# A change to a kernel

A Trainium2 kernel in raw Bass. Each change is traced through the code before it is run; then its result is given, and at the end why.

## The inputs

From the reference program:

~~~python
D_MODEL = 1024
BATCH = 1
SEQ = 1024
DEPTH = 1
DEC_BATCH = 8
DEC_SEQ = 8
PAST_LEN = 4096
PAGE_SIZE = 128
MLA_HEADS = 8
NOPE_DIM = 64
ROPE_DIM = 32
V_DIM = 64
Q_LORA = 384
KV_LORA = 256
MLA_WIDTH = MLA_HEADS * V_DIM
MLA_SCALE = (NOPE_DIM + ROPE_DIM) ** -0.5
ROPE_THETA = 10000.0
Q_BLOCK = 128
CONV_DIM = D_MODEL // 2
CONV_WIDTH = 3
MEM_LEN = 256
X_HEADS = 4
X_HEAD_DIM = 128
X_WIDTH = X_HEADS * X_HEAD_DIM
X_SCALE = X_HEAD_DIM ** -0.5
N_BRANCH = 3
NORM_EPS = 1e-6
DEEPNORM_ALPHA = (2 * DEPTH) ** 0.25
DEEPNORM_BETA = (8 * DEPTH) ** -0.25
NEG_INF = -1e30
SPLIT_SIZES = (Q_LORA, KV_LORA, ROPE_DIM, MLA_WIDTH,
               CONV_DIM, CONV_DIM, CONV_DIM, CONV_DIM,
               X_WIDTH, X_WIDTH, N_BRANCH * D_MODEL)
IN_COLS = int(sum(SPLIT_SIZES))
SPLIT_POINTS = tuple(int(v) for v in np.cumsum(SPLIT_SIZES)[:-1])
kernel_name = "hybrid_mla_shortconv_memxattn_step"
~~~

The reference program's inputs, by name, type and shape:

~~~text
x_prompt: float32 [1, 1024, 1024]
x_sample: float32 [8, 8, 1024]
mem_prompt: float32 [1, 256, 1024]
cache_ckv: float32 [1, 320, 128, 256]
cache_kr: float32 [1, 320, 128, 32]
cache_conv: float32 [1, 8, 2, 512]
cache_mem_k: float32 [1, 8, 256, 4, 128]
cache_mem_v: float32 [1, 8, 256, 4, 128]
page_table: int32 [8, 32]
w_in: float32 [1, 1024, 7328]
q_norm_g: float32 [1, 384]
kv_norm_g: float32 [1, 256]
w_uq: float32 [1, 384, 768]
w_uk: float32 [1, 256, 8, 64]
w_uv: float32 [1, 256, 8, 64]
conv_w: float32 [1, 3, 512]
w_mk: float32 [1, 1024, 512]
w_mv: float32 [1, 1024, 512]
w_p_mla: float32 [1, 512, 1024]
w_p_conv: float32 [1, 512, 1024]
w_p_x: float32 [1, 512, 1024]
w_o: float32 [1, 1024, 1024]
ln_g: float32 [1, 1024]
ln_b: float32 [1, 1024]
~~~

## The kernel

This version passes the check below. Parts that the changes do not touch are left out, as marked.

~~~python
from contextlib import ExitStack
import numpy as np
import concourse.bass as bass
from concourse import mybir
F32 = mybir.dt.float32
F32R = mybir.dt.float32r
I32 = mybir.dt.int32
ALU = mybir.AluOpType
ACT = mybir.ActivationFunctionType
AX = mybir.AxisListType.X
P = 128
BANK = 512
TOP = 229344
D = 1024
KT = D // P
# ... lines 16 to 20 left out
NT = NPT + 1
PAST, PAGE = 4096, 128
NPAGES = PAST // PAGE
H, NOPE, ROPE, VD = 8, 64, 32, 64
QK = NOPE + ROPE
HALF = ROPE // 2
QL, KVL = 384, 256
QT, CT = QL // P, KVL // P
MLAW, CONVD, XH, XD = H * VD, D // 2, 4, 128
XW = XH * XD
LAT = QL + KVL + ROPE
MLA_SCALE = float(QK) ** -0.5
X_SCALE = float(XD) ** -0.5
# ... lines 34 to 51 left out
def rows(i):
    return P if i < NPT else NS
def f32(ap):
    return ap.bitcast(F32)
class Map:
    def __init__(self, nc, at):
        self.nc, self.at = nc, at
    def __call__(self, name, shape, dt=F32):
        n = 4
        for s in shape[1:]:
            n *= s
        t = self.nc.alloc_sbuf_tensor_at(name, shape, dt, offset=self.at)
        self.at += (n + 31) // 32 * 32
        return t
def project_latents(nc, ps, a, k, at):
    m = Map(nc, k["low"])
    xs, junk = m("p1_xs", [P, 2, D]), m("p1_junk", [P, QL])
# ... lines 69 to 81 left out
    whl, wll = m("p1_whl", [P, KT, LAT], F32R), m("p1_wll", [P, KT, LAT], F32R)
    whq, wlq = m("p1_whq", [P, KT, XW], F32R), m("p1_wlq", [P, KT, XW], F32R)
    k["w_end"] = m.at
    def halves(u):
        return (whl, wll, u) if u < KT else (whq, wlq, u - KT)
# ... lines 87 to 96 left out
    krt, krs = m("p2_krt", [P, NT, ROPE]), m("p2_krs", [P, NT, ROPE])
    k["kr"] = m("p2_kr", [P, NT, ROPE])
# ... lines 99 to 111 left out
    with ExitStack() as c:
        sem = lambda n: k["sem"]("p1_" + n)
        x_stored = sem("x_stored")
# ... lines 115 to 122 stand in the diff
        wh_done, wl_done = sem("wh_done"), sem("wl_done")
        lat_done, squared, kept = sem("lat_done"), sem("squared"), sem("kept")
        qx_done, qx_kept, zeroed = sem("qx_done"), sem("qx_kept"), sem("zeroed")
# ... lines 126 to 129 left out
        def _(sp):
            sp.dma_start(k["ident"][:, :], a["ident"]).then_inc(consts, 16)
            def w_dma(u):
                if u >= RAW:
                    sp.wait_ge(wl_done, u - RAW + 1)
                    if u - RAW < KT:
                        sp.wait_ge(wl2_done, u - RAW + 1)
                src = w_in[u % KT * P:(u % KT + 1) * P]
                src = src[:, 0:LAT] if u < KT else src[:, C_QX:C_QX + XW]
                sp.dma_start(wr[:, u % RAW, 0:width(u)], src).then_inc(w_got[u % RAW], 16)
# ... lines 140 to 146 left out
            def b_store(n):
# ... lines 148 to 150 left out
                sp.wait_ge((xh_done, xl_done)[part], tiles)
                src = (xh, xl)[part][:, kh * KH:(kh + 1) * KH, (2 * pp + th) * PW:(2 * pp + th + 1) * PW]
                sp.dma_start(k["x_kept"][(B11, B21, B22)[blk]][part][:, :, pp * PW:(pp + 1) * PW], f32(src)
                             ).then_inc(x_stored, 16)
            def x_dma(i):
# ... lines 156 to 167 stand in the diff
                if i < 6:
                    w_dma(KT + 2 * i - 4)
                    w_dma(KT + 2 * i - 3)
# ... lines 171 to 179 left out
            sp.dma_start(gq[:, :], a["q_norm_g"][0].rearrange("(t p) -> p t", p=P),
                         allow_slow_non_contiguous=True).then_inc(got, 16)
            sp.dma_start(gkv[:, :], a["kv_norm_g"].broadcast_to([P, KVL])).then_inc(got, 16)
            sp.wait_ge(wl_done, NW)
            sp.dma_start(k["cos"][:, :, :], a["cos"]).then_inc(got, 16)
            sp.dma_start(k["sin"][:, :, :], a["sin"]).then_inc(got, 16)
            sp.dma_start(k["causal"][:, :], a["causal"]).then_inc(got, 16)
# ... lines 187 to 193 left out
                t_store(n)
            sp.wait_ge(x_stored, 16 * 12)
            for z in range(4, SETS):
# ... lines 197 to 221 stand in the diff
                    for n, (x, w) in enumerate(((xh, whl), (xh, wll), (xl, whl))):
# ... lines 223 to 233 stand in the diff
            pe.wait_ge(xl_done, NT)
            pe.wait_ge(wh_done, NW)
            pe.wait_ge(wl_done, NW)
            for h in range(XH):
                for n, (t0, tn) in enumerate(PIECES):
# ... lines 239 to 242 left out
                    for t in range(KT):
                        for j, (w, x) in enumerate(((whq, xh), (whq, xl), (wlq, xh))):
# ... lines 245 to 248 left out
        def _(act):
            def x_hi(i):
                r = rows(i)
                act.wait_ge(turned, i + 1)
                src = ps[:, 2 * (i % 2):2 * (i % 2) + 2, :].rearrange("p b (j w) -> p (b j) w", w=P)
                nc.scalar.activation(xh[:, :, i * P:i * P + r], src[:, :, 0:r], ACT.Copy).then_inc(xh_done, 1)
            def w_hi(u):
                hi, _, t = halves(u)
                act.wait_ge(w_got[u % RAW], 16 * (u // RAW + 1))
                nc.scalar.activation(hi[:, t, :], wr[:, u % RAW, 0:width(u)], ACT.Copy).then_inc(wh_done, 1)
            def squares(i):
                r = rows(i)
                act.wait_ge(kept, i + 1)
                if i:
                    act.wait_ge(squared, 2 * i)
                nc.scalar.activation(junk[0:r, :], k["tok"][0:r, i, 0:QL], ACT.Square,
                                     accum_out=k["ssq"][0:r, i, 0:1]).then_inc(squared, 1)
                act.wait_ge(squared, 2 * i + 1)
# ... lines 267 to 280 stand in the diff
                    w_hi(KT + 2 * i + 1)
                squares(i)
            act.wait_ge(mean, 1)
            nc.scalar.activation(rt[:, :, :], ms[:, :, :], ACT.Sqrt).then_inc(root, 1)
            act.wait_ge(lat_done, NT)
# ... lines 286 to 288 left out
            for h in range(XH):
                for n, (t0, tn) in enumerate(PIECES):
# ... lines 291 to 297 left out
                    if pn < tn:
                        last = nc.scalar.activation(k["qx_s"][:, h, :], ps[:, g % 4, pn:tn], ACT.Copy, scale=X_SCALE)
# ... lines 300 to 305 stand in the diff
                dve.tensor_tensor(wll[:, t, CUT:LAT], wr[:, t % RAW, CUT:LAT], f32(whl[:, t, CUT:LAT]), ALU.subtract
                                  ).then_inc(wl2_done, 1)
            def x_lo(i):
                r = rows(i)
                dve.wait_ge(xh_done, i + 1)
                src = ps[:, 2 * (i % 2):2 * (i % 2) + 2, :].rearrange("p b (j w) -> p (b j) w", w=P)
                tok = slice(i * P, i * P + r)
                dve.tensor_tensor(xl[:, :, tok], src[:, :, 0:r], f32(xh[:, :, tok]), ALU.subtract).then_inc(xl_done, 1)
            def make(n):
                z, again = t_set(n)
                kt, pp, cols = t_place(n)
                dve.wait_ge(xl_done, NT if pp else 5)
# ... lines 318 to 324 left out
                dve.tensor_tensor(f[:, :, :].rearrange("p (k h) w -> p k h w", k=2), by_block(xh), by_block(xl), ALU.add
# ... lines 326 to 328 left out
                dve.wait_ge(t_step, 4 * n + 2)
                dve.tensor_tensor(f[:, 3, :], f[:, 3, :], f[:, 0, :], ALU.subtract).then_inc(t_step, 1)
# ... lines 331 to 347 stand in the diff
                        make(n)
            dve.wait_ge(squared, 2 * NT)
            for j, n in ((0, QL), (1, KVL)):
                last = dve.tensor_scalar(ms[:, :, j:j + 1], k["ssq"][:, :, j:j + 1], 1.0 / n, EPS, ALU.mult, ALU.add)
# ... lines 352 to 355 left out
            dve.wait_ge(got, 80)
            for i in range(NT):
                r = rows(i)
                dve.tensor_scalar(tok[0:r, i, 0:QL], tok[0:r, i, 0:QL], rstd[0:r, i, 0:1], None, ALU.mult)
                dve.scalar_tensor_tensor(out=tok[0:r, i, QL:QL + KVL], in0=tok[0:r, i, QL:QL + KVL],
                                         scalar=rstd[0:r, i, 1:2], in1=gkv[0:r, :], op0=ALU.mult,
                                         op1=ALU.mult).then_inc(normed, 1)
# ... lines 363 to 366 left out
            for t in range(QT):
                dve.tensor_scalar(uq[:, t, :], uq[:, t, :], gq[:, t:t + 1], None, ALU.mult).then_inc(uq_step, 1)
# ... lines 369 to 378 left out
            for tt, r in ((slice(0, NPT), P), (slice(NPT, NT), NS)):
                dve.tensor_tensor(krt[0:r, tt], raw[0:r, tt], k["cos"][0:r, tt], ALU.mult)
                dve.tensor_tensor(krs[0:r, tt, 0:HALF], raw[0:r, tt, HALF:ROPE], k["sin"][0:r, tt, 0:HALF], ALU.mult)
                dve.tensor_tensor(krs[0:r, tt, HALF:ROPE], raw[0:r, tt, 0:HALF], k["sin"][0:r, tt, HALF:ROPE],
                                  ALU.mult).then_inc(kr_step, 1)
            dve.wait_ge(kr_step, 2)
            dve.tensor_tensor(kr[:, 0:NPT], krt[:, 0:NPT], krs[:, 0:NPT], ALU.add)
            dve.tensor_tensor(kr[0:NS, NPT], krt[0:NS, NPT], krs[0:NS, NPT], ALU.add)
# ... lines 387 to 391 left out
        def _(pool):
# ... lines 393 to 398 left out
            pool.wait_ge(lat_done, NT)
# ... lines 400 to 403 left out
def key_ends(k, u):
    cols = slice(u // 4 * BANK, (u // 4 + 1) * BANK)
    _, _, kh, kl = k["split"]
# ... lines 407 to 409 left out
def keys_product(pe, ps, k, u):
    tokens = slice(u // 4 * BANK, (u // 4 + 1) * BANK)
# ... lines 412 to 420 left out
def make_qkv(nc, ps, a, k, at, block):
# ... lines 422 to 425 left out
    t1, t2 = m("p2_t1", [P, H, ROPE]), m("p2_t2", [P, H, ROPE])
# ... lines 427 to 438 left out
    with ExitStack() as c:
        sem = lambda n: k["sem"]("p2_" + n)
# ... lines 441 to 467 left out
        def _(pe):
            def turn(p):
                i = order[p]
                r, s = rows(i), p % 2
                if p >= 2:
                    pe.wait_ge(ch_done, p - 1)
                    pe.wait_ge(cl_done, p - 1)
                for t in range(QT + CT):
                    at_ = (2 * s, t * P) if t < QT else (2 * s + 1, (t - QT) * P)
                    last = pe.transpose(ps[:, at_[0], at_[1]:at_[1] + r], tok[0:r, i, t * P:(t + 1) * P],
                                        k["ident"][0:r, 0:r])
                if i == NPT:
                    last = pe.transpose(ps[0:ROPE, 2 * s + 1, CT * P:CT * P + r], kr[0:r, i, :], k["ident"][0:r, 0:r])
                last.then_inc(turned, 1)
# ... lines 482 to 593 left out
        def _(dve):
# ... lines 595 to 606 left out
            def rope(p):
# ... lines 608 to 617 left out
                dve.tensor_tensor(t2[0:r, :, HALF:ROPE], qr[:, :, 0:HALF], sin[:, :, HALF:ROPE], ALU.mult).then_inc(q_rope, 1)
                dve.wait_ge(q_rope, 2 * p + 1)
                dve.tensor_tensor(qr, t1[0:r], t2[0:r], ALU.add).then_inc(q_rope, 1)
# ... lines 621 to 643 left out
def prompt_attention(nc, ps, a, k, at, block):
# ... lines 645 to 669 left out
    def chunks(g):
# ... lines 671 to 680 left out
        _, g, m = item
# ... lines 682 to 684 left out
    with ExitStack() as c:
        sem = lambda n: k["sem"]("p3_" + n)
# ... lines 687 to 716 left out
        def _(pe):
            def turn(item):
                _, n, part = item
                p = place[item]
                if p >= 2:
                    wait_out(pe, ring[p - 2])
                for j in range(4):
                    i = (part % 2) * 4 + j
                    src = k["q"][:, i, n * QK:(n + 1) * QK]
                    last = pe.transpose(ps[0:QK, 4 + p % 2, j * P:(j + 1) * P], src, k["ident"][:, :])
                last.then_inc(turned, 1)
# ... lines 728 to 799 left out
        def _(act):
# ... lines 801 to 831 left out
            for g in range(NB + LAG + 1):
                mine = [item for item in chunks(g - LAG) if chunk_no[item] % 2 == 0]
# ... lines 834 to 849 left out
        def _(dve):
# ... lines 851 to 861 left out
            def row_max(n):
# ... lines 863 to 867 left out
                dve.tensor_tensor(src[:, w - P:w], src[:, w - P:w], k["causal"][:, :], ALU.add).then_inc(masked, 1)
# ... lines 869 to 875 left out
            def join(g):
# ... lines 877 to 884 left out
                dve.tensor_tensor(out[:, q0:QB], ps[0:VD, 6 + g % 2, q0:QB], low[:, g % 2, q0:QB],
                                  ALU.add).then_inc(y_done, 1)
            for g in range(NB + LAG + 1):
                mine = [item for item in chunks(g - LAG) if chunk_no[item] % 2 == 1]
# ... lines 889 to 905 left out
        def _(pool):
            for n in range(NU):
                w = (units[n][1] + 1) * P
                pool.wait_ge(recd, n + 1)
                nc.gpsimd.tensor_scalar(pr[:, n % PR, 0:w], pr[:, n % PR, 0:w], rec[:, n % PR:n % PR + 1], None,
                                        ALU.mult).then_inc(normed, 1)
# ... lines 912 to 927 stand in the diff
    m = Map(nc, e["end"])
    e["raw_c"] = m("p5_rawc", [P, NAT, ROWK, KVL])
    e["raw_in"] = [k["sem"](f"p5_raw_in{j}") for j in range(NAT)]
    e["raw_r_in"] = [k["sem"](f"p5_raw_r_in{j}") for j in range(RAWR)]
    e["q_rows"] = Map(nc, k["q_rows_at"])("p5_q_rows", [P, 2, KVL // 32, H * DECS])
    e["q_in"] = [k["sem"](f"p5_q_in{j}") for j in range(2)]
    e["keys_done"] = k["sem"]("p5_keys_done")
    m = Map(nc, k["keys_at"])
    e["kT"], e["rT"] = m("p5_kT", [P, 2 * S, 4, KVL // 32, 32]), m("p5_rT", [P, 2 * S, 4, 32])
    return e
KEYS_EARLY = (7, 11, 15, 19, 23, 27, 32, 32)
def key_slot(n):
    return (n + S) % (2 * S)
def raw_slot(h):
    return (h + NAT - 2) % NAT
def turn_key_group(dve, e, n):
    h, part = n // 2, slice(n % 2 * 4, n % 2 * 4 + 4)
    dve.wait_ge(e["raw_in"][raw_slot(h)], 16 * (h // NAT + 1))
# ... lines 946 to 955 stand in the diff
def gather_pages(nc, a, e, h):
    x = h - IN_FLIGHT
    if x >= 0:
# ... lines 959 to 971 stand in the diff
    mem, memTh = k["mem"], m("p4_memTh", [P, KT, MEM], F32R)
    wuk, qlat, qrope = k["ukv"][:, 0], e["qlat"], e["qrope"]
# ... lines 974 to 977 left out
    pr, pt = m("p4_pr", [P, PR, MEM]), m("p4_pt", [P, 2, MT, BANK])
# ... lines 979 to 987 left out
    NU = len(units)
    k["y_x_rest"] = (*units[NU - 4], 5 + (NU // 4 - 1) % 2)
# ... lines 990 to 996 stand in the diff
        mh_done, ml_done, wh_done, wk_low, wv_low = (sem("mh_done"), sem("ml_done"), sem("wh_done"), sem("wk_low"),
                                                     sem("wv_low"))
# ... lines 999 to 1002 left out
        block = c.enter_context(nc.Block())
        @block.sync
# ... lines 1005 to 1013 stand in the diff
                for z in range(4):
                    sp.dma_start(k["q_kept"][:, :, 4 * t + z, :].rearrange("b r w -> r b w"),
# ... lines 1016 to 1022 left out
            sp.wait_ge(got, 16)
            sp.wait_ge(out, 32)
        @block.tensor
        def _(pe):
# ... lines 1027 to 1032 left out
            def memory(kind, low, chunks):
                for t in chunks:
# ... lines 1035 to 1057 left out
            for t in range(CT):
                for half in range(2):
                    memory(1, wv_low, [2 + 2 * t + half])
                    for h in range(4 * half, 4 * half + 4):
                        last = pe.matmul(ps[:, LAT_BANK[t], h * NS:(h + 1) * NS], wukT[:, h, t * P:(t + 1) * P],
                                         qsT[:, h, :], start=True, stop=True)
            last.then_inc(lat_done, 1)
# ... lines 1065 to 1107 left out
        def _(act):
# ... lines 1109 to 1141 left out
            def keep_y(f):
                i, h = units[4 * f]
                act.wait_ge(o_done, f + 1)
                nc.scalar.activation(k["y_x"][:, h, i * P:i * P + BANK], ps[:, 5 + f % 2, :], ACT.Copy).then_inc(y_kept, 1)
# ... lines 1146 to 1153 left out
        def _(dve):
# ... lines 1155 to 1170 left out
            for j in range(4):
                last = dve.tensor_copy(by_seq(qrope[j * ROPE:(j + 1) * ROPE]),
# ... lines 1173 to 1178 left out
                                           ps[z * NOPE:(z + 1) * NOPE, 5 + t, :].rearrange("p (j w) -> p j w", w=P))
            last.then_inc(uk_kept, 1)
# ... lines 1181 to 1189 stand in the diff
                                       ps[:, LAT_BANK[t], :].rearrange("p (h b w) -> p h b w", b=DECB, w=DECS))
            last.then_inc(lat_kept, 1)
            dve.wait_ge(k_turned, 1)
# ... lines 1193 to 1195 left out
            for n in range(NU + 1):
# ... lines 1197 to 1202 left out
                if n:
# ... lines 1204 to 1209 left out
                    dve.tensor_scalar(pr[:, q, :], pr[:, q, :], rec[:, q:q + 1], None, ALU.mult).then_inc(normed, 1)
                for x in [x for x, behind in enumerate(KEYS_EARLY) if behind == n]:
                    turn_key_group(dve, e, x)
                    if x % 2:
                        turn_rotary(dve, e, x - 1).then_inc(e["keys_done"], 1)
        @block.gpsimd
        def _(pool):
            clear_old()
            for t in range(KT):
# ... lines 1219 to 1229 stand in the diff
X_PARTS = ((B11, T1, T2), (B21, T3), (B22, T4))
T_ORDER = (T1, T2, T3, T4)
X_BLOCK = 4 * KH * 2 * PW
# ... lines 1233 to 1235 left out
def load_x(sp, k, late, blk, part):
    sp.dma_start(f32(late["x"][blk][part][:, :, :]), k["x_kept"][blk][part]).then_inc(late["x_in"][blk], 16)
def split_high(nc, act, e, n):
    blk = T_ORDER[n]
    hi, lo = e["x"][blk]
    act.wait_ge(e["x_in"][blk], e["x_all"][blk])
# ... lines 1242 to 1246 left out
def late_space(nc, k, e, at, dec_at):
# ... lines 1248 to 1253 left out
    assert m.at <= at + 4 * (2 * NT * ROPE + CT * NS + NS + KVL) == dec_at
# ... lines 1255 to 1260 left out
    x_in = [k["sem"](f"p7_x_in{z}") for z in range(3)]
    late["x_in"] = {blk: x_in[z] for z, part in enumerate(X_PARTS) for blk in part}
    late["x_all"] = {blk: 16 * sum(1 if b in T_ORDER else 2 for b in part) for part in X_PARTS for blk in part}
    late["t_high"], late["t_low"] = k["sem"]("p7_t_high"), k["sem"]("p7_t_low")
    def x_free(blk, part):
        lo = x_at + X_AT[blk, part] * X_BLOCK
        size = 4 * ROWK * KVL
        assert e["raw_r_end"] <= lo and lo + X_BLOCK <= e["end"] + NAT * size
        lo -= e["end"]
        slots = range(max(lo, 0) // size, (lo + X_BLOCK - 1) // size + 1)
        return 2 * max(max(h for h in range(NH) if raw_slot(h) == s) for s in slots) + 2
    late["x_free"] = x_free
    return late
def decode_attention(nc, ps, a, k, at, e, late, clear_old):
    R = H * DECS
    HK = BANK // 2
    NB = KVL // 32
    raw_c, raw_r, raw_in, raw_r_in = e["raw_c"], e["raw_r"], e["raw_in"], e["raw_r_in"]
    qlat, qrope, mask, wuv = e["qlat"], e["qrope"], e["mask"], k["ukv"][:, 1]
    q_rows, q_in = e["q_rows"], e["q_in"]
    kT, rT = e["kT"], e["rT"]
    m = Map(nc, at + 8 * S * P * (NB + 1))
# ... lines 1283 to 1292 left out
    def bank_at(n):
        return 4 if n // S == 1 else 0
# ... lines 1295 to 1299 left out
    with ExitStack() as c:
        sem = lambda n: k["sem"]("p5_" + n)
        keys_done, scored, s_done = e["keys_done"], sem("scored"), sem("s_done")
# ... lines 1303 to 1314 left out
        def _(sp):
            for b in range(2, DECB):
                sp.wait_ge(scored, (b - 1) * G // S)
                load_queries(sp, k, e, b)
                if b >= DECB - KV_EARLY:
                    x = b - (DECB - KV_EARLY)
                    sp.wait_ge(keys_done, NH - 9 + 3 * x)
                    load_mem(sp, a, late["kv"][:, x], x, k["kv_early"][x])
            mid = list(range(KV_EARLY, KV_EARLY + KV_MID))
            for blk, part in X_EARLY:
                if mid and late["x_free"](blk, part) >= NG - LAG:
                    sp.wait_ge(scored, NG // S)
# ... lines 1327 to 1332 left out
        def _(pe):
# ... lines 1334 to 1347 left out
            def scores(n, part):
# ... lines 1349 to 1351 left out
                if 0 in part:
# ... lines 1353 to 1355 left out
                    else:
                        pe.wait_ge(s_done, S if n == 2 * S else item(b, n % G))
                    pe.wait_ge(keys_done, n // 2 + 2)
                for d in part:
                    for f in range(2):
                        for i in range(4):
                            rows = slice(32 * i, 32 * (i + 1))
# ... lines 1363 to 1367 left out
                for f in range(2):
                    for i in range(4):
                        rows = slice(32 * i, 32 * (i + 1))
# ... lines 1371 to 1496 left out
        def _(dve):
            def keys(n):
                if n >= 2 * S:
                    dve.wait_ge(scored, (n - 2 * S) // S + 1)
                turn_key_group(dve, e, n)
                turn_key_group(dve, e, n + 1)
                turn_rotary(dve, e, n).then_inc(keys_done, 1)
# ... lines 1504 to 1507 left out
            def keep_scores(n):
                b, g = n // G, n % G
                it = item(b, g)
                dve.wait_ge(scored, n // S + 1)
# ... lines 1512 to 1519 left out
                if g == G - 1:
# ... lines 1521 to 1528 left out
                    dve.tensor_tensor_reduce(sn[:, s, :], ps[0:R, bank_at(n), S * 64:S * 64 + NS], mask[:, b, :], 1.0, -3e38,
                                             ALU.add, ALU.max, gmax[0:R, s, G:G + 1]).then_inc(s_done, 1)
# ... lines 1531 to 1546 left out
            def total(b):
# ... lines 1548 to 1553 left out
                dve.tensor_reduce(tot[:, s:s + 1], tots[:, s, :], AX, ALU.add).then_inc(tot_done, 1)
# ... lines 1555 to 1557 left out
                dve.tensor_tensor(one(tsum, 0, R), one(tot, 0, R), one(tlow, 0, R), ALU.add).then_inc(tot_sum, 1)
# ... lines 1559 to 1565 left out
            def finish(b):
                dve.wait_ge(pv_done, (b + 1) * G)
                dve.wait_ge(recd, b + 1)
                dve.tensor_scalar(on[:, :], ps[:, acc(b), 0:KVL], rec[:, b % 2:b % 2 + 1], None, ALU.mult).then_inc(o_normed, 1)
# ... lines 1570 to 1579 left out
            for n in range(0, NG, S):
                p = n - LAG
                if p >= 0 and p % G == S:
                    total(p // G)
                early_keys = keys_at(n)[:1] if n > S else []
                for x in early_keys:
                    keys(x)
                for x in range(n, n + S):
# ... lines 1588 to 1591 left out
            for p in range(NG - G, NG, 2):
                probs(p)
                if p == NG - G:
                    finish(DECB - 2)
                if p == NG - G + 2:
                    place_out(DECB - 2)
                if p == NG - G + 4:
# ... lines 1599 to 1601 left out
            dve.wait_ge(pv_done, NG)
# ... lines 1603 to 1607 left out
        @block.gpsimd
        def _(pool):
            def fetch(h):
# ... lines 1611 to 1623 stand in the diff
def merge_groups():
    groups = []
    for j in (0, 2):
# ... lines 1627 to 1629 left out
    for br in BRANCHES:
        groups += [("gate", br, d, C_G + br * D + d * P) for d in range(0, KT, 2)]
# ... lines 1632 to 1639 left out
def merge_space(nc, k, at, late):
# ... lines 1641 to 1660 left out
    e["s_done"], e["w_hi"], e["w_lo"] = k["sem"]("p7_s_done"), k["sem"]("p7_w_hi"), k["sem"]("p7_w_lo")
# ... lines 1662 to 1694 left out
def w_high(nc, act, e, q):
    wait_source(act, e, q)
    nc.scalar.activation(e["w"][:, q % NW, 0], w_source(e, q), ACT.Copy).then_inc(e["w_hi"], 1)
def w_low(nc, pool, e, q):
    pool.wait_ge(e["w_hi"], q + 1)
    nc.gpsimd.tensor_tensor(e["w"][:, q % NW, 1], w_source(e, q), f32(e["w"][:, q % NW, 0]), ALU.subtract
                            ).then_inc(e["w_lo"], 1)
def w_sum(dve, e, g, i):
    n = 2 * g
    first, second = e["sums"]
    if i == S1:
        wait_raw(dve, e, n + 1)
        wait_raw(dve, e, n)
        if g:
            dve.wait_ge(e["w_lo"], NPROD * (g - 1) + S3 + 1)
        op = dve.tensor_tensor(first[:, :, :], raw_half(e, n, 1), raw_half(e, n + 1, 1), ALU.add)
    elif i == S2:
        if g:
            dve.wait_ge(e["w_lo"], NPROD * (g - 1) + S4 + 1)
        dve.wait_ge(e["s_done"], 4 * g + 1)
        op = dve.tensor_tensor(second[:, :, :], first[:, :, :], raw_half(e, n, 0), ALU.subtract)
    elif i == S3:
        dve.wait_ge(e["w_lo"], NPROD * g + S1 + 1)
        dve.wait_ge(e["s_done"], 4 * g + 2)
        op = dve.tensor_tensor(first[:, :, :], raw_half(e, n, 0), raw_half(e, n, 1), ALU.subtract)
    else:
        dve.wait_ge(e["w_lo"], NPROD * g + S2 + 1)
        op = dve.tensor_tensor(second[:, :, :], raw_half(e, n + 1, 0), second[:, :, :], ALU.subtract)
    op.then_inc(e["s_done"], 1)
def wait_raw_free(sp, e, n):
# ... lines 1725 to 1727 left out
    if old < RU1:
        g = old // 2
        sp.wait_ge(e["s_done"], 4 * g + 3 + old % 2)
        sp.wait_ge(e["w_lo"], NPROD * g + (A22 if old % 2 else A11) + 1)
    else:
        sp.wait_ge(e["w_lo"], NQ1 + 2 * (old - RU1) + 2)
def cross_decode(nc, ps, a, k, at, e):
# ... lines 1735 to 1755 left out
    with ExitStack() as c:
        sem = lambda n: k["sem"]("p6_" + n)
# ... lines 1758 to 1762 left out
        got = sem("got")
# ... lines 1764 to 1770 left out
        def _(sp):
            for b in range(FIRST, DECB):
                load_mem(sp, a, kv(b), b, kv_in[b])
            sp.dma_start(cc[:, :], a["cache_conv"][0].rearrange("b k c -> (b k) c")).then_inc(got, 16)
            for w in range(CONV_W):
                sp.dma_start(cw[:, w, :], a["conv_w"][0, w].rearrange("(t p) -> p t", p=P),
                             allow_slow_non_contiguous=True).then_inc(got, 16)
# ... lines 1778 to 1785 left out
        def _(pe):
            def turn(b):
                pe.wait_ge(kv_in[b], 32)
                if b >= 2:
                    pe.wait_ge(kt_low, b - 1)
                    pe.wait_ge(kt_high, b - 1)
                for h in range(XH):
                    for j in range(MT):
                        last = pe.transpose(ps[:, 2 * (b % 2) + h // 2, (h % 2) * MEM + j * P:(h % 2) * MEM + (j + 1) * P],
                                            kv(b)[:, 0, j, h * P:(h + 1) * P], k["ident"][:, :])
                last.then_inc(k_turned, 1)
# ... lines 1797 to 1829 left out
            def turn_conv():
                pe.wait_ge(got, 16 * (1 + CONV_W))
# ... lines 1832 to 1914 left out
def merge(nc, ps, a, k, e):
# ... lines 1916 to 1975 left out
    with ExitStack() as c:
        sem = lambda n: k["sem"]("p7_" + n)
        w_hi, w_lo = e["w_hi"], e["w_lo"]
        prod_done = sem("prod_done")
        kept = {0: sem("s1_kept"), 1: sem("p5_kept"), 2: sem("u2_kept")}
# ... lines 1981 to 2011 left out
        def dest(g, o, second=0):
            tile, half = tile_half(o)
# ... lines 2014 to 2023 left out
        def _(sp):
            def store_gate(g, o):
                _, br, d, _ = groups[g]
                tile, half = tile_half(o)
# ... lines 2028 to 2032 left out
                sp.dma_start(cols(k["g_kept"][br, d + tile], half), slots[:, s % RST]).then_inc(g_out[s % RST], 16)
# ... lines 2034 to 2099 left out
            sp.dma_start(g_b[:, :], a["ln_g"].broadcast_to([P, D])).then_inc(ln_in, 16)
            sp.dma_start(b_b[:, :], a["ln_b"].broadcast_to([P, D])).then_inc(ln_in, 16)
            for part, half in two:
                sp.dma_start(g_two[part, :], a["ln_g"][:, half].broadcast_to([NS, BANK])).then_inc(ln_in, 16)
                sp.dma_start(b_two[part, :], a["ln_b"][:, half].broadcast_to([NS, BANK])).then_inc(ln_in, 16)
            def r_dma(i):
# ... lines 2106 to 2112 left out
                sp.dma_start(xr[0:rows(i), i % 2, :], x_src(i, "x_prompt", "x_sample")).then_inc(r_in[i % 2], 16)
# ... lines 2114 to 2116 left out
            sp.wait_ge(w_lo, NQ)
# ... lines 2118 to 2123 left out
            for i in range(NT):
# ... lines 2125 to 2127 left out
                if i < NT - 1:
                    sp.dma_start(x_src(i, "y_p", "y_s"), hb[0:rows(i), i % 2, :]).then_inc(out[i % 2], 16)
# ... lines 2130 to 2136 left out
        def _(pe):
            def product(g, i):
                q = NPROD * g + i
                if g == 0:
                    if X_OF[i] in T_ORDER:
                        pe.wait_ge(e["t_low"], T_ORDER.index(X_OF[i]) + 1)
                    else:
                        pe.wait_ge(e["x_in"][X_OF[i]], e["x_all"][X_OF[i]])
# ... lines 2145 to 2148 left out
                elif i == S2:
                    pe.wait_ge(kept[0], g + 1)
                elif i == A12 and g:
                    pe.wait_ge(added[0], g)
                elif i == S3:
                    pe.wait_ge(kept[2], g + 1)
                elif i == S4:
                    pe.wait_ge(kept[1], g + 1)
                elif i == A22:
                    pe.wait_ge(added[1], g + 1)
                pe.wait_ge(w_hi, q + 1)
                pe.wait_ge(w_lo, q + 1)
# ... lines 2161 to 2172 left out
            for p in range(NJ):
                bi = p // KT
                q = NQ1 + p
                pe.wait_ge(w_hi, q + 1)
                pe.wait_ge(w_lo, q + 1)
# ... lines 2178 to 2231 left out
        def _(act):
            def keep(g, i):
                if g:
                    act.wait_ge(added[(0, 1, 2)[i]], g)
                nc.scalar.activation(temp[i][:, :, :], sums(g, CHAIN[i]), ACT.Copy).then_inc(kept[i], 1)
# ... lines 2237 to 2310 left out
        def _(dve):
            def add(g, o):
                chain, i, part = ((2, A12, 0), (0, S3, 1), (1, S4, 2))[o]
                dve.wait_ge(prod_done, NPROD * g + i + 1)
                dve.wait_ge(kept[part], g + 1)
                wait_dest(dve, g, o)
                dve.tensor_tensor(dest(g, o), sums(g, chain), temp[part][:, :, :], ALU.add).then_inc(added[o], 1)
            n_silu = [0]
            n_conv = [0]
            def finish(g, o):
                kind, br, j, _ = groups[g]
                tile, half = tile_half(o)
# ... lines 2323 to 2329 left out
                if kind == "z":
                    if o < 3:
                        dve.wait_ge(sg_done, 3 * kinds[:g].count("z") + o + 1)
                    y = co[:, tile, :] if br == 1 else u_src[BRANCHES.index(br)][:, j + tile, :]
                    dve.tensor_tensor(v, v, dest(g, o, 1), ALU.mult).then_inc(silu, 1)
# ... lines 2335 to 2339 left out
                    dve.tensor_tensor(y, v, y, ALU.mult).then_inc(used, 2)
                elif kind == "b":
                    y = cols(co[:, tile, :], half)
                    dve.wait_ge(conv_step, n_conv[0])
                    dve.tensor_tensor(y, v, y, ALU.mult).then_inc(used, 1)
# ... lines 2345 to 2392 left out
            def lower(q):
                if NW <= q < NQ:
                    dve.wait_ge(w_hi, q + 1)
                    if q == NW:
                        dve.wait_ge(w_lo, NW)
                    dve.tensor_tensor(w[:, q % NW, 1], w_source(e, q), f32(w[:, q % NW, 0]), ALU.subtract
                                      ).then_inc(w_lo, 1)
# ... lines 2400 to 2443 left out
            for p in range(NJ):
                bi, d = divmod(p, KT)
                for n, (t0, tn) in enumerate(PIECES):
# ... lines 2447 to 2455 left out
                    if bi == 0:
                        dve.tensor_tensor(dst, src, gate, ALU.mult).then_inc(freed, 1)
# ... lines 2458 to 2463 left out
                    dve.tensor_tensor(z, src, gate, ALU.mult).then_inc(freed, 1)
                    if bi == 2 and n == 0 and d:
                        m_low(d - 1)
                if bi:
                    dve.wait_ge(freed, NP * (p + 1))
                    dst, z = mt[:, d, :], stage[:, d % 2, :]
                    if bi == 1:
                        dve.tensor_tensor(dst, dst, z, ALU.add).then_inc(summed, 1)
                    else:
                        dve.wait_ge(summed, d + 1)
                        dve.tensor_tensor(z, z, dst, ALU.add).then_inc(zed, 1)
# ... lines 2475 to 2490 left out
            for i in range(NT):
# ... lines 2492 to 2501 left out
                dve.scalar_tensor_tensor(out=h, in0=xr[0:r, s, 0:width], scalar=ALPHA, in1=src, op0=ALU.mult,
                                         op1=ALU.add).then_inc(h_done, 1)
# ... lines 2504 to 2514 left out
                dve.tensor_scalar(one(ve), mv[0:r, s, 1:2], EPS, None, ALU.add).then_inc(eps_in, 1)
# ... lines 2516 to 2518 left out
                dve.scalar_tensor_tensor(out=h, in0=h, scalar=mv[0:r, s, 0:1], in1=g_w[0:r, :],
                                         op0=ALU.subtract, op1=ALU.mult).then_inc(scaled, 1)
                dve.wait_ge(scaled, i + 1)
                dve.scalar_tensor_tensor(out=h, in0=h, scalar=one(rs), in1=b_w[0:r, :],
                                         op0=ALU.mult, op1=ALU.add).then_inc(ready, 1)
def hybrid_step(nc, a):
    with ExitStack() as c:
        ps = c.enter_context(nc.psum_tensor("ps", [P, 8, BANK], F32))
        keep = Map(nc, (nc.sbuf_base + 63) // 32 * 32)
        sems = []
        def sem(name):
            sems.append(nc.alloc_semaphore(name=name))
            return sems[-1]
# ... lines 2532 to 2574 left out
        before = len(sems)
# ... lines 2576 to 2583 left out
def tables():
# ... lines 2585 to 2599 left out
    row_in = (np.arange(P) % RPP)[:, None]
# ... lines 2601 to 2618 left out
    for name, shape in _OUTS:
# ... lines 2620 to 2623 left out
~~~

## The check

Each version is built for the chip and then run in the instruction-level simulator with its race detector on. The run must end, and the outputs must be finite and agree with the reference within bounds. A version can fail by a data race, a semaphore race, a deadlock, NaN or inf, wrong values, a read of memory that it has not written, or a refusal by the build. The simulator fills memory that was never written with NaN and refuses most reads of bytes that still belong to an earlier tile.

## Change 1, to the kernel above

~~~diff
--- before.py
+++ after.py
@@ -115,8 +115,9 @@
         got, mean, root, rs, normed = sem("got"), sem("mean"), sem("root"), sem("rs"), sem("normed")
         kr_step, uq_step, w_split, kv_split, kv_low = (sem("kr_step"), sem("uq_step"), sem("w_split"), sem("kv_split"),
                                                        sem("kv_low"))
-        consts = sem("consts")
-        x_in = [sem("x_in0"), sem("x_in1")]
+        consts, blanked = sem("consts"), sem("blanked")
+        blank = f32(wlq[:, KT - 1, 0:BANK])
+        x_in, x_first = [sem("x_in0"), sem("x_in1")], sem("x_first")
         w_got = [sem(f"w_in{j}") for j in range(RAW)]
         wl2_done = sem("wl2_done")
         turned, xh_done, xl_done = sem("turned"), sem("xh_done"), sem("xl_done")
@@ -156,12 +157,15 @@
                 if i >= 2:
                     sp.wait_ge(turned, i - 1)
                 src = a["x_prompt"][0, i * P:(i + 1) * P] if i < NPT else a["x_sample"].rearrange("b s d -> (b s) d")
-                sp.dma_start(xs[0:rows(i), i % 2, :], src).then_inc(x_in[i % 2], 16)
+                if i == 0:
+                    sp.dma_start(xs[:, 0, 0:D // 2], src[:, 0:D // 2]).then_inc(x_first, 16)
+                    sp.dma_start(xs[:, 0, D // 2:D], src[:, D // 2:D]).then_inc(x_in[0], 16)
+                else:
+                    sp.dma_start(xs[0:rows(i), i % 2, :], src).then_inc(x_in[i % 2], 16)
             x_dma(0)
-            for u in range(4):
-                w_dma(u)
+            w_dma(0)
             x_dma(1)
-            for u in range(4, KT):
+            for u in range(1, KT):
                 w_dma(u)
             for i in range(2, NT):
                 x_dma(i)
@@ -197,25 +201,30 @@
                 sp.wait_ge(t_out[z], 32)
         @block.tensor
         def _(pe):
-            pe.wait_ge(consts, 16)
             def turn(i):
                 r = rows(i)
-                pe.wait_ge(x_in[i % 2], 16 * (i // 2 + 1))
+                if i == 0:
+                    pe.wait_ge(x_first, 16)
+                else:
+                    pe.wait_ge(x_in[i % 2], 16 * (i // 2 + 1))
                 if i >= 2:
                     pe.wait_ge(xh_done, i - 1)
                     pe.wait_ge(xl_done, i - 1)
                 for t in range(KT):
+                    if i == 0 and t == KT // 2:
+                        pe.wait_ge(x_in[0], 16)
                     last = pe.transpose(ps[:, 2 * (i % 2) + t // 4, (t % 4) * P:(t % 4) * P + r],
                                         xs[0:r, i % 2, t * P:(t + 1) * P], k["ident"][0:r, 0:r])
                 last.then_inc(turned, 1)
-            def latents(i):
+            def latents(i, chunks):
                 r, b = rows(i), 4 + 2 * (i % 2)
                 tok = slice(i * P, i * P + r)
-                pe.wait_ge(xh_done, i + 1)
-                pe.wait_ge(xl_done, i + 1)
-                if i >= 2:
-                    pe.wait_ge(kept, i - 1)
-                for t in range(KT):
+                if 0 in chunks:
+                    pe.wait_ge(xh_done, i + 1)
+                    pe.wait_ge(xl_done, i + 1)
+                    if i >= 2:
+                        pe.wait_ge(kept, i - 1)
+                for t in chunks:
                     if i == 0:
                         for half_done in (wh_done, wl_done, wl2_done):
                             pe.wait_ge(half_done, t + 1)
@@ -223,11 +232,24 @@
                         on = dict(start=(t == 0 and n == 0), stop=(t == KT - 1 and n == 2))
                         pe.matmul(ps[0:r, b, 0:QL], x[:, t, tok], w[:, t, 0:QL], **on)
                         last = pe.matmul(ps[0:r, b + 1, 0:LAT - QL], x[:, t, tok], w[:, t, QL:LAT], **on)
-                last.then_inc(lat_done, 1)
+                if KT - 1 in chunks:
+                    last.then_inc(lat_done, 1)
+            def idle_products(count):
+                for _ in range(count):
+                    pe.matmul(ps[:, 7, :], blank[:, 0:P], blank[:, :], start=True, stop=True)
+            pe.wait_ge(blanked, 1)
+            idle_products(2)
+            pe.wait_ge(consts, 16)
             turn(0)
             turn(1)
-            for i in range(NT):
-                latents(i)
+            idle_products(2)
+            for t in range(KT):
+                latents(0, [t])
+                latents(1, [t])
+                if t == 3 or t == 5:
+                    turn(2 + (t - 3) // 2)
+            for i in range(2, NT):
+                latents(i, range(KT))
                 if i + 2 < NT:
                     turn(i + 2)
             pe.wait_ge(xh_done, NT)
@@ -267,14 +289,15 @@
                 nc.scalar.activation(junk[0:r, 0:KVL], k["tok"][0:r, i, QL:QL + KVL], ACT.Square,
                                      accum_out=k["ssq"][0:r, i, 1:2]).then_inc(squared, 1)
             x_hi(0)
-            for u in range(4):
+            w_hi(0)
+            x_hi(1)
+            for u in range(1, KT):
                 w_hi(u)
-            x_hi(1)
-            for u in range(4, KT):
-                w_hi(u)
+            x_hi(2)
+            x_hi(3)
             act.wait_ge(zeroed, 2)
             for i in range(NT):
-                if i + 2 < NT:
+                if 2 <= i < NT - 2:
                     x_hi(i + 2)
                 if i < 4:
                     w_hi(KT + 2 * i)
@@ -300,6 +323,7 @@
                     last.then_inc(qx_kept, 1)
         @block.vector
         def _(dve):
+            dve.memset(blank[:, :], 0.0).then_inc(blanked, 1)
             dve.memset(k["ssq"][NS:P, NT - 1, :], 1.0).then_inc(zeroed, 2)
             def w_lo(t):
                 dve.wait_ge(wh_done, t + 1)
@@ -331,17 +355,18 @@
                 dve.wait_ge(t_step, 4 * n + 3)
                 dve.tensor_tensor(f[:, 2, :], f[:, 2, :], f[:, 3, :], ALU.subtract).then_inc(t_step, 1)
             x_lo(0)
-            for t in range(4):
+            w_lo(0)
+            x_lo(1)
+            for t in range(1, KT):
                 w_lo(t)
-            x_lo(1)
-            for t in range(4, KT):
-                w_lo(t)
+            x_lo(2)
+            x_lo(3)
             for i in range(NT):
                 r, b = rows(i), 4 + 2 * (i % 2)
                 dve.wait_ge(lat_done, i + 1)
                 dve.tensor_copy(k["tok"][0:r, i, 0:QL], ps[0:r, b, 0:QL])
                 dve.tensor_copy(k["tok"][0:r, i, QL:LAT], ps[0:r, b + 1, 0:LAT - QL]).then_inc(kept, 1)
-                if i + 2 < NT:
+                if 2 <= i < NT - 2:
                     x_lo(i + 2)
                 if i >= 5:
                     for n in (2 * (i - 5), 2 * (i - 5) + 1):
@@ -912,16 +937,17 @@
 G = NPAGES // 4
 NG = DECB * G
 S, LAG, AHEAD, NSC, IN_FLIGHT = 4, G, 6, G + 4, 4
-ROWK, NH, NAT, RAWR = 8, NG // 2, 10, 4
-RPP = PAGE // ROWK
+ROWK, NH, NAT = 8, NG // 2, 10
+ROTK, NR, RAWR = 2 * ROWK, NH // 2, 2
+RPP = PAGE // ROTK
 def decode_space(nc, k, at):
     e = {}
     m = Map(nc, at)
     e["qlat"], e["qrope"] = m("p5_qlat", [P, CT, DECB, H * DECS]), m("p5_qrope", [P, DECB, H * DECS])
     e["mask"] = m("p5_mask", [H * DECS, DECB, NS])
-    e["rows"] = m("p5_rows", [P, NH], I32)
+    e["rows"], e["rot_rows"] = m("p5_rows", [P, NR, 2], I32), m("p5_rot_rows", [P, NR], I32)
     e["row_in"] = m("p5_row_in", [P, 1])
-    e["raw_r"] = m("p5_rawr", [P, RAWR, ROWK * ROPE])
+    e["raw_r"] = m("p5_rawr", [P, RAWR, ROTK * ROPE])
     e["raw_r_end"] = m.at
     e["end"] = k["top"] + 4 * QT * H * QK - 4 * ROWK * NAT * KVL
     assert m.at <= e["end"]
@@ -946,10 +972,11 @@
     return dve.transpose(e["kT"][:, key_slot(n)].rearrange("p a d w -> p (a d w)"),
                          e["raw_c"][:, raw_slot(h), part].rearrange("p a c -> p (a c)"))
 def turn_rotary(dve, e, n):
-    h = n // 2
-    dve.wait_ge(e["raw_r_in"][h % RAWR], 16 * (h // RAWR + 1))
+    r, half = n // 4, n // 2 % 2
+    dve.wait_ge(e["raw_r_in"][r % RAWR], 16 * (r // RAWR + 1))
     x = key_slot(n)
-    return dve.transpose(e["rT"][:, x:x + 2].rearrange("p x a w -> p (x a w)"), e["raw_r"][:, h % RAWR, :])
+    return dve.transpose(e["rT"][:, x:x + 2].rearrange("p x a w -> p (x a w)"),
+                         e["raw_r"][:, r % RAWR, half * ROWK * ROPE:(half + 1) * ROWK * ROPE])
 def load_queries(sp, k, e, b):
     for i in range(4):
         sp.dma_start(e["q_rows"][32 * i:32 * (i + 1), b % 2, :, :], k["q_kept"][b]).then_inc(e["q_in"][b % 2], 16)
@@ -959,13 +986,15 @@
         nc.gpsimd.wait_ge(e["raw_in"][raw_slot(x)], 16 * (x // NAT + 1))
     rows_in = a["cache_ckv"].rearrange("o n (p a) c -> (o n p) (a c)", a=ROWK)
     nc.gpsimd.indirect_dma_start(e["raw_c"][:, raw_slot(h), :, :].rearrange("p a c -> p (a c)"), None, rows_in,
-                                 bass.IndirectOffsetOnAxis(e["rows"][:, h:h + 1], 0),
-                                 bounds_check=RPP * a["cache_ckv"].shape[1] - 1).then_inc(e["raw_in"][raw_slot(h)], 16)
-def gather_rotary(nc, a, e, h):
-    rows_in = a["cache_kr"].rearrange("o n (p a) c -> (o n p) (a c)", a=ROWK)
-    nc.gpsimd.indirect_dma_start(e["raw_r"][:, h % RAWR, :], None, rows_in,
-                                 bass.IndirectOffsetOnAxis(e["rows"][:, h:h + 1], 0),
-                                 bounds_check=RPP * a["cache_kr"].shape[1] - 1).then_inc(e["raw_r_in"][h % RAWR], 16)
+                                 bass.IndirectOffsetOnAxis(e["rows"][:, h // 2, h % 2:h % 2 + 1], 0),
+                                 bounds_check=2 * RPP * a["cache_ckv"].shape[1] - 1).then_inc(e["raw_in"][raw_slot(h)], 16)
+def gather_rotary(nc, a, e, r):
+    if r >= RAWR:
+        nc.gpsimd.wait_ge(e["keys_done"], 2 * (r - RAWR) + 2)
+    rows_in = a["cache_kr"].rearrange("o n (p a) c -> (o n p) (a c)", a=ROTK)
+    nc.gpsimd.indirect_dma_start(e["raw_r"][:, r % RAWR, :], None, rows_in,
+                                 bass.IndirectOffsetOnAxis(e["rot_rows"][:, r:r + 1], 0),
+                                 bounds_check=RPP * a["cache_kr"].shape[1] - 1).then_inc(e["raw_r_in"][r % RAWR], 16)
 def cross_prompt(nc, ps, a, k, at, e, clear_old):
     m = Map(nc, at)
     MT = MEM // P
@@ -990,7 +1019,8 @@
     with ExitStack() as c:
         sem = lambda n: k["sem"]("p4_" + n)
         w_got, out = sem("w_got"), k["stored"][1]
-        got, pages_in, rows_done = sem("got"), sem("pages_in"), sem("rows_done")
+        got, pages_in = sem("got"), sem("pages_in")
+        rot_rows_done, rows_done = sem("rot_rows_done"), sem("rows_done")
         q_turned, q_kept, uk_turned, uk_kept = sem("q_turned"), sem("q_kept"), sem("uk_turned"), sem("uk_kept")
         lat_done, lat_kept = sem("lat_done"), sem("lat_kept")
         turned, kv_done, kv_kept = sem("turned"), sem("kv_done"), sem("kv_kept")
@@ -1005,9 +1035,10 @@
         def _(sp):
             sp.dma_start(e["row_in"][:, :], a["row_in"]).then_inc(pages_in, 16)
             sp.dma_start(w[1][:, :, :], a["w_mv"][0].rearrange("(t p) n -> p t n", p=P)).then_inc(w_got, 16)
-            for j in range(ROWK):
-                src = a["page_table"].rearrange("b (q j) -> j (b q)", j=ROWK)[j:j + 1, :].broadcast_to([RPP, NH])
-                sp.dma_start(e["rows"][RPP * j:RPP * (j + 1), :], src, allow_slow_non_contiguous=True).then_inc(pages_in, 16)
+            for j in range(ROTK):
+                src = a["page_table"].rearrange("b (q j) -> j (b q)", j=ROTK)[j:j + 1, :].broadcast_to([RPP, NR])
+                sp.dma_start(e["rot_rows"][RPP * j:RPP * (j + 1), :], src,
+                             allow_slow_non_contiguous=True).then_inc(pages_in, 16)
             sp.dma_start(e["mask"][:, :, :], a["new_mask"]).then_inc(got, 16)
             sp.wait_ge(lat_kept, 1)
             for t in range(CT):
@@ -1181,9 +1212,13 @@
             for j in range(MT):
                 dve.wait_ge(kv_done, j + 1)
                 dve.tensor_copy(mkv[:, 0, j, :], ps[:, KV_BANK[0][j], :]).then_inc(kv_kept, 1)
-            dve.wait_ge(pages_in, 16 * (ROWK + 1))
-            dve.tensor_scalar(e["rows"][:, :], e["rows"][:, :], float(RPP), e["row_in"][:, :], ALU.mult, ALU.add
-                              ).then_inc(rows_done, 1)
+            dve.wait_ge(pages_in, 16 * (ROTK + 1))
+            dve.tensor_scalar(e["rot_rows"][:, :], e["rot_rows"][:, :], float(RPP), e["row_in"][:, :], ALU.mult, ALU.add
+                              ).then_inc(rot_rows_done, 1)
+            dve.wait_ge(rot_rows_done, 1)
+            for s in range(2):
+                last = dve.tensor_scalar(e["rows"][:, :, s], e["rot_rows"][:, :], 2.0, float(s), ALU.mult, ALU.add)
+            last.then_inc(rows_done, 1)
             dve.wait_ge(lat_done, 1)
             for t in range(CT):
                 last = dve.tensor_copy(by_seq(qlat[:, t]),
@@ -1219,11 +1254,12 @@
                 pool.wait_ge(wh_done, KT + t + 1)
                 nc.gpsimd.tensor_tensor(wl[:, 1, t, :], w[1][:, t, :], f32(wh[:, 1, t, :]), ALU.subtract).then_inc(wv_low, 1)
             pool.wait_ge(rows_done, 1)
-            for h in range(RAWR):
-                gather_rotary(nc, a, e, h)
+            for x in range(RAWR):
+                gather_rotary(nc, a, e, x)
             pool.wait_ge(kv_done, 4)
             for h in range(NAT):
                 gather_pages(nc, a, e, h)
+            gather_rotary(nc, a, e, RAWR)
 X_AT = {(T4, 1): 0, (T4, 0): 1, (B22, 1): 2, (B22, 0): 3, (T2, 1): 4, (B21, 0): 5, (B21, 1): 6, (T3, 0): 7,
         (B11, 0): 8, (B11, 1): 9, (T1, 0): 10, (T1, 1): 11, (T2, 0): 12, (T3, 1): 13}
 X_EARLY = [(T2, 1), (B21, 0), (B11, 0), (B11, 1), (T1, 1)]
@@ -1611,13 +1647,11 @@
                 if NAT <= h < NH:
                     pool.wait_ge(pv_done, 2 * (h - NAT) + 2)
                     gather_pages(nc, a, e, h)
-                if RAWR <= h < NH:
-                    pool.wait_ge(keys_done, h - RAWR + 1)
-                    gather_rotary(nc, a, e, h)
-            fetch(RAWR)
             for n in range(0, NG, S):
                 pool.wait_ge(scored, n // S + 1)
                 fetch(n // 2 + 5)
+                if n // S + RAWR + 1 < NR:
+                    gather_rotary(nc, a, e, n // S + RAWR + 1)
                 fetch(n // 2 + 6)
             clear_old()
 BRANCHES = (2, 0, 1)
~~~

### Trace

1. The hunks in order.
- Phase 1 setup: adds `blanked` and `x_first`, plus `blank`, an F32 view of `wlq[:, 7, 0:512]`.
- SP: tile 0 is loaded as two halves. The load order becomes w0, x1, w1..w7.
- PE: `latents` takes chunks, `idle_products` writes bank 7, tiles 0 and 1 are interleaved, and turns 2 and 3 come earlier.
- ACT and DVE: the order becomes x0, w0, x1, w1..w7, x2, x3. DVE also gains a memset.
- Decode space: ROTK=16, NR=16, RAWR=2, RPP=8, a new `rot_rows`, and `rows` as [P,16,2].
- `turn_rotary`, `gather_pages` and `gather_rotary` get new indices. The page table is loaded by 16 DMAs, and row numbers take two steps on DVE.
- Pool: two rotary gathers, ten page gathers, then rotary 2. In decode, one rotary gather per step.

2. Is `blank` written before PE reads it? `dve.memset(blank[:, :], 0.0).then_inc(blanked, 1)` is DVE's first instruction, and PE waits `blanked` 1 before `idle_products(2)`. Operands are F32, with 128 stationary and 512 moving columns. The output is 512 fp32, exactly one 2 KiB bank, which meets the Trainium skill's PSUM rule of one bank per matmul.

3. Who overwrites `blank` later? `wlq[:, 7]` is the low half of unit 15, which needs high unit 15. ACT makes that by `w_hi(KT + 2 * i + 1)` at i=3, after `squares(2)` waited `kept` 3. `kept` 3 follows `lat_done` 3, which PE raises after all four idle products. The subtraction's own wait is left out, but it consumes `whq[:, 7]`, so it needs that product. The order holds.

4. Does bank 7 clash? Tile 1 has b=6, so its second product uses bank 7. PE issues it after the idle products, and the skill's PSUM page says matmul writes land in issue order. At t=0, n=0 `start` is true and overwrites the leftovers. DVE reads bank 7 only after `lat_done` 2. Tile 0 uses banks 4 and 5, so the interleaved groups never share a zero region.

5. Halved tile 0. Columns 0:512 raise `x_first` to 16 and columns 512:1024 raise `x_in[0]` to 16. `turn(0)` waits the first before t=0 and the second at t=4, column 512. `x_dma(2)` waits `turned` 1, after both halves were read, then brings `x_in[0]` to 32, which `turn(2)` expects. No two loads race on one count.

6. Early turns. At t=3 `turn(2)` writes banks 0 and 1 after `xh_done` 1 and `xl_done` 1. At t=5, 2+(5-3)//2=3, so `turn(3)` writes banks 2 and 3 after counts 2. Both read-outs of the old contents are finished. The main PE loop then turns 4..8 after latents 2..6, and ACT and DVE take x 4..8 at i=2..6. All nine tiles are served once.

7. Can this order stall? `x_hi(2)` needs `turned` 3, hence `x_dma(2)`, which follows w7. SP's waits for w1..w7 concern low units at most 7-RAW, produced from w_hi and w_lo before either engine reaches tile 2. `x_dma(3)` follows w8 and w9. w9 needs `wl_done` 10-RAW, at most 8 for RAW of 2 or more, all before `x_hi(2)`. RAW's value is left out, but the old code loaded, split and waited with a ring indexed `u % RAW`; a value of 1 is not suggested anywhere. PE's t=7 waits need counts 8, made before x2. DVE reaches `lat_done` 1 after `x_lo(3)`, which needs `turned` 4, issued at t=5. No cycle appears.

8. Interleaved waits. For tile 1, `latents(1,[t])` has no weight waits, but `latents(0,[t])` just waited counts t+1 on the same queue. For tile 2, `0 in chunks` holds for the range, so `kept` 1 is waited before reuse of banks 4 and 5.

9. Row arithmetic. Partition p holds page p//8 of 16, with `row_in` p%8 from `tables` using RPP=8. The rotary row 8*page+p%8 covers tokens 16*(p%8)..+15. The latent row is 2*that+s = 16*page+2*(p%8)+s, covering 8 tokens at offset 8s. Page gather h uses rows[h//2, h%2]. Rotary uses r=n//4 and half=n//2%2, i.e. h//2 and h%2. For n=6: h=3, r=1, half 1. These match. The batch boundary h=4b is r=2b, and the table gives b*2+q. Token order changes, but keys and values come from the same `raw_c` slot, and the visible mask covers only the new tokens. Bounds are 16N-1 and 8N-1, correct for rows of 8 and 16 tokens.

10. Are row numbers written in time? There are 17 loads, and `pages_in` waits 16*17=272. The 16 table loads fill partitions 8j..8j+7, all 128. The in-place scale raises `rot_rows_done`, waited before the two reads. Pool waits `rows_done`, raised by the later DVE instruction, which covers both columns and `rot_rows`. Values are small integers, exact in the fp32 ALU.

11. Rotary ring of two. Slot 0 holds r=0, read for n=0 and n=2, which raise `keys_done` to 1 and 2. The r=2 gather waits 2. In general r waits 2(r-2)+2, exactly both halves of r-2. Those halves waited the old DMA count, so `raw_r_in` cannot mix increments. In cross_prompt the early keys reach `keys_done` 4 by groups 0..7, using r=0 and 1, both already gathered. The pool wait there is met at x=3 without later pool work.

12. Decode steps k=n/4 issue r=k+3: 3 at k=0, 4 at k=1, 15 at k=12, then none. All 16 are covered. At k=0 the wait is 4, already met. At k=1 it is 6, needing keys(10): `scored` 1, r=2 and page 5, all available. At k=12 it is 28, needing keys(54): `scored` 12, r=13 from k=10 and page 27 from k=11. Pool has already waited `scored` 13. The delayed `fetch(2k+6)` serves keys 4k+12, beyond that wait. `keys_at` is left out, but PE itself requires `keys_done` 2k+4 for the next score group, so DVE must produce it without that later page.

13. Space and semaphores. `rows` stays 128 bytes, `raw_r` stays 4*256*4=2*512*4=4096, and `rot_rows` adds 64. Two asserts constrain the shifted `raw_r_end`; their bases are left out, so the total cannot be formed. Semaphores change by +3-2=+1. The total is also unseen.

14. Weighing. No fault was found. The riskiest new access is the two-slot rotary overwrite, closed by `wait_ge(e["keys_done"], 2 * (r - RAWR) + 2)`. Residual risk lies in the 64-byte shift and left-out scheduling lines. The forecast is a pass.

Verdict before the run: it passes the check (chance of passing: 83 in 100).

### Result

The version passed the check. It also gave the right result on a Trainium2 chip.

## Why change 1 passed

A near version failed with a data race:

~~~text
RaceCondition: Single-core race (core 0)
WRITE(p1_wll_71) without proper synchronization with prior op READ(p1_wll_71) which is PE instruction #20, but this WRITE is only synchronized with PE instructions through #18.
Prior Instruction I-245 :  PE Matmult out=[dt.float32@ps_set+3584:[[4096, 128], [1, 512]]] in=[dt.float32@p1_wll_71_set+4704:[[5376, 128], [1, 512]], dt.float32@p1_wll_71_set+4704:[[5376, 128], [1, 128]]] start_tensor_calc=True stop_tensor_calc=True tile_size=(128, 128) tile_position=(0, 0) 
[cut]
~~~

From that version to this one:

~~~diff
--- before.py
+++ after.py
@@ -117,5 +117,5 @@
                                                        sem("kv_low"))
         consts, blanked = sem("consts"), sem("blanked")
-        blank = f32(wll[:, KT - 1, 0:BANK])
+        blank = f32(wlq[:, KT - 1, 0:BANK])
         x_in, x_first = [sem("x_in0"), sem("x_in1")], sem("x_first")
         w_got = [sem(f"w_in{j}") for j in range(RAW)]
~~~

The fragile place is the zeroed `blank`, borrowed from a weight buffer and read again by the second `idle_products(2)` after `turn(1)`. The code rule is that the buffer's real writer must be ordered after PE's last dummy read.

In the near version `blank` was `wll[:, KT - 1, 0:BANK]`. The message shows PE instruction #20 reading offset 4704 = 7*672 and writing at 3584 = 7*512, bank 7. Two idle products and 16 transposes make 18, so #20 is the last idle product. The low half for t=7 is made in the first weight loop. PE order reaches it through `turned` 2, `xh_done` and the weight split, which covers PE only through #18. The part of the message shown does not name the writer: `w_lo(7)` writes columns `CUT:LAT`, and the writer of the columns below `CUT` is left out.

The passing line, `blank = f32(wlq[:, KT - 1, 0:BANK])`, moves the loan to unit 15. Its high half comes at i=3, after `act.wait_ge(kept, i + 1)` in `squares(2)`. `kept` 3 needs `lat_done` 3, raised by PE after #20. The Trainium skill's TensorE page says matmuls complete in program order. The write of `wlq[:, 7]` itself is left out; it must read `whq[:, 7]`.

The rotary ring of two holds by `wait_ge(e["keys_done"], 2 * (r - RAWR) + 2)`.

The trace in hindsight. The forecast was right. Step 3 decided it: it followed `blank` to its later overwrite and placed that behind `kept` 3, the order the near version lacked. Recounted: 17 loads give 272, r=15 waits for 28, which is `keys(54)`, and semaphores grow by one. Step 3 rested on the left-out writer of `wlq`, step 7 on an unprinted RAW ("not suggested anywhere"), step 12 on left-out `keys_at`, step 13 on unformed space and semaphore totals. The simulator pass settles these doubts for that check, and the correct chip result agrees.

To carry over. To carry over, as a rule: when a change borrows a buffer as dummy matmul input, find its first real writer and check that this writer is ordered, directly or through other engines' waits, after PE's last dummy read, not merely after an earlier one.
